# A change to a kernel

A Trainium2 kernel in raw Bass. Each change is traced through the code before it is run; then its result is given, and at the end why.

## The inputs

From the reference program:

~~~python
D_MODEL = 1024
BATCH = 1
SEQ = 512
DEPTH = 2
N_A = DEPTH // 2
N_B = DEPTH - N_A
N_VRES = max(N_A - 1, 0)
HEAD_DIM = 64
N_HEADS = D_MODEL // HEAD_DIM
D_FF = 4 * D_MODEL
DECAY_LORA = 64
AAA_LORA = 64
MV_LORA = 32
GATE_LORA = 160
Q_BLOCK = 128
N_MOD = 6
NORM_EPS = 1e-6
GN_EPS = 64e-5
L2_EPS = 1e-12
CTX_LEN = 256
GRID_W = 64
N_MIXERS = 2
EXPAND = 2
D_INNER = EXPAND * D_MODEL
MLSTM_HEADS = 4
MLSTM_HEAD_DIM = D_INNER // MLSTM_HEADS
CHUNK = 64
CONV_K = 3
FOURIER_GROUPS = 8
FOURIER_GROUP_DIM = D_INNER // FOURIER_GROUPS
N_MLSTM_LAYERS = (DEPTH + 1) // 2
N_FOURIER_LAYERS = DEPTH // 2
LAST_MLSTM = ((DEPTH - 1) // N_MIXERS) * N_MIXERS
EPS = 1e-6
H = MLSTM_HEADS
DH = MLSTM_HEAD_DIM
_drawn_inputs = setup_inputs
def setup_inputs(seed=0):
    out = dict(first_inputs(seed))
    for name, value in second_inputs(seed + 1).items():
        if name != "x":
            out[name + "_2"] = value
    return out
def setup_inputs(seed=0):
    import zlib
    import numpy as np
    out = dict(_drawn_inputs(seed))
    spreads = {}
    factors = {'rw_w1': 8.0,
     'rw_w2': 8.0,
     'rw_kk': 3.925,
     'rw_ka': 3.745,
     'rw_lnw': 4.175,
     'rw_lnb': 6.234,
     'kv_norm_g': 8.0,
     'kv_mod_b': 8.0,
     'kv_kg': 8.0,
     'fx_qg': 8.0,
     'm_conv_b_2': 2.97,
     'm_b_i_2': 8.0}
    for name, (base, spread) in spreads.items():
        noise = np.random.default_rng([zlib.crc32(name.encode()), seed]).standard_normal(out[name].shape)
        drawn = base * np.exp(spread * noise) if base else spread * noise
        out[name] = __import__('jax').numpy.asarray(drawn.astype(out[name].dtype))
    for name, factor in factors.items():
        out[name] = (out[name] * factor).astype(out[name].dtype)
    return out
~~~

## The kernel

This version passes the check below. Parts that the changes do not touch are left out, as marked.

~~~python
from contextlib import ExitStack
import numpy as np
import concourse.bass as bass
from concourse import mybir
F32 = mybir.dt.float32
F32R = mybir.dt.float32r
ACT = mybir.ActivationFunctionType
ALU = mybir.AluOpType
AX = mybir.AxisListType
ds = bass.ds
P = 128
T = 512
D = 1024
KT = D // P
# ... lines 15 to 17 left out
E2 = 2048
ET = E2 // P
CH = 64
NC = T // CH
BLK = 2048
RAW, SPL = 2, 2
COND_TURN = 12
# ... lines 25 to 31 stand in the diff
    return np.ascontiguousarray(np.asarray(v).reshape(-1, P).T)
def blocks(w, width=256, kt=8):
    w = np.asarray(w)
    rows, n = w.shape
    b = w.reshape(rows // (P * kt), kt, P, n // width, width).transpose(3, 0, 2, 1, 4)
    b = b.reshape(-1, P, kt * width)
    out = np.zeros((b.shape[0], P, BLK), w.dtype)
# ... lines 39 to 44 left out
def stream(x):
    def mlp(i):
        up, down = x["mlp_up"][i], x["mlp_down"][i]
# ... lines 48 to 71 left out
    seq += [("split", f"mlp0_{j}", b) for j, b in enumerate(mlp(0))]
# ... lines 73 to 79 left out
    seq += [("split", f"mlp1_{j}", b) for j, b in enumerate(mlp(1))]
    w_in = x["m_w_in_2"][0]
    wif = np.asarray(x["m_w_if_2"][0])
    for h in range(4):
        c = slice(512 * h, 512 * (h + 1))
# ... lines 85 to 104 left out
def vectors(x):
# ... lines 106 to 125 left out
    bias = np.zeros((P, 1), np.float32)
# ... lines 127 to 140 left out
    up, upi = same * (i[:, None] < i[None]), same * (i[:, None] <= i[None])
# ... lines 142 to 159 left out
def layout(x):
    seq = stream(x)
    vec, con = vectors(x), constants()
# ... lines 163 to 172 left out
    vat, cat = {}, {}
    for table, parts in ((vat, vec), (cat, con)):
# ... lines 175 to 185 left out
class Engine:
    def __init__(self, book, name):
        self.book, self.name, self.latest = book, name, None
        self.made, self.took = {}, {}
    def up(self, sem):
        self.made[sem] = self.made.get(sem, 0) + 1
        self.latest = sem
        return sem, 1
    def up16(self, sem):
        self.made[sem] = self.made.get(sem, 0) + 16
        self.latest = sem
        return sem, 16
# ... lines 198 to 201 left out
    def last(self):
        return self.latest, self.book.base.get(self.latest, 0) + self.made[self.latest]
    def need(self, sem, k=1):
        self.took[sem] = self.took.get(sem, 0) + k
        return sem, self.book.base.get(sem, 0) + self.took[sem]
# ... lines 207 to 212 left out
    def loop(self, e, n, body):
# ... lines 214 to 226 left out
        self.nc, self.ctx, self.base, self.sems = nc, ctx, {}, {}
        self.engines = [Engine(self, n) for n in ("pe", "act", "dve", "pool", "sp")]
    def sem(self, name):
        if name not in self.sems:
            self.sems[name] = self.ctx.enter_context(self.nc.semaphore(name))
        return self.sems[name]
# ... lines 233 to 237 left out
def program(nc, A, out, plan, vat, cat, stop=None):
    ctx = ExitStack()
    with ctx:
        book = Book(nc, ctx)
        PE, AC, VE, GP, SP = book.engines
        sem = book.sem
        def fixed(name, shape, dt=F32):
            return ctx.enter_context(nc.sbuf_tensor(name, shape, dt))
# ... lines 246 to 252 left out
        vec = fixed("vec_sb", [P, A["vec"].shape[1]])
# ... lines 254 to 267 left out
        def tiles(name, at, n=None, dt=F32, shape=None):
            shape = shape or [P, n, T]
            words = int(np.prod(shape[1:]))
            assert at * T + words <= NT * T, (name, at, words, NT)
            if name not in named:
                named[name] = nc.alloc_sbuf_tensor_at(name, shape, dt, offset=off0 + at * 2048)
            return named[name]
        ps = ctx.enter_context(nc.psum_tensor("ps", [P, 8, 512], F32))
        def V(name, i=None, n=1):
            at, width = vat[name]
            return vec[:, at:at + width] if i is None else vec[:, at + i:at + i + n]
        def C(name):
            at, width = cat[name]
            return con[:, at:at + width]
        ident, ones, head = C("ident"), C("ones"), C("head")
        raws = [kind for kind, _, n in plan for _ in range(n)]
        seqno, firsts, n_split, n_raw = [], {}, 0, 0
        for kind, name, n in plan:
# ... lines 286 to 300 left out
        def load_weights(sp, upto):
            upto = min(upto, len(raws))
            while sent["dma"] < upto:
# ... lines 304 to 313 left out
                def one(k, i):
# ... lines 315 to 327 left out
        def split_weights(pool, upto):
            upto = min(upto, n_split)
            while sent["pool"] < upto:
# ... lines 331 to 337 left out
                def one(k, i):
# ... lines 339 to 427 left out
        def norm_act(e, src, bank_no, shift=None, n=T, hi=None):
# ... lines 429 to 433 left out
            e.activation(rms[:, 0, :n], ps[:, bank_no, :n], ACT.Sqrt, bias=C("epsn"),
                         scale=1.0 / D).then_inc(*AC.up(sem("rms")))
            if hi is not None:
                for k in range(KT):
                    e.wait_ge(*AC.need(sem("scaled")))
                    e.activation(hi(k), nt[:, k % 2, :n], ACT.Identity,
                                 bias=shift(k)).then_inc(*AC.up(sem("rounded")))
        def norm_dve(e, src, gain, shift=None, n=T, hi=None, lo=None, plain=None):
# ... lines 442 to 496 left out
                def _(sp):
                    for j, b in enumerate(bufs):
                        n = int(np.prod(b.shape[1:]))
                        sp.dma_start(out[:, j * 4096:j * 4096 + n], b[:].rearrange("p k c -> p (k c)")).then_inc(*SP.up16(sem("dbg")))
                        sp.wait_ge(*SP.need(sem("dbg"), 16))
        x_sb = tiles("x", 0, KT)
# ... lines 503 to 506 left out
                sp.dma_start(vec[:], A["vec"]).then_inc(*SP.up16(sem("vec_loaded")))
# ... lines 508 to 514 left out
            def _(pool):
                for k, name in enumerate(LAGGED):
                    pool.memset(started[:, k:k + 1], 0.0).then_inc(*GP.up(sem(name)))
                split_weights(pool, ahead("mod0")[1])
            @block.scalar
            def _(act):
                act.wait_ge(*AC.need(sem("vec_loaded"), 16))
                act.activation(cact[:], V("c"), ACT.Silu).then_inc(*AC.up(sem("cond")))
                act.activation(cact3[:].rearrange("p c k -> p (c k)"), V("c3"),
                               ACT.Silu).then_inc(*AC.up(sem("cond")))
            @block.tensor
            def _(pe):
                pe.wait_ge(*PE.need(sem("cond"), 2))
                cond_blocks(pe, "mod0", cact[:].rearrange("p (k c) -> p k c", c=1), 1, ps[:, 7, :])
            @block.vector
            def _(dve):
                dve.wait_ge(w_cond, firsts["mod0"][1] + 8)
                dve.wait_ge(*VE.need(sem("vec_loaded"), 16))
                dve.tensor_tensor(mod[0][:, :16], ps[:, 7, :16], V("modb0", 0, 16), ALU.add).then_inc(*VE.up(sem("dve")))
# ... lines 534 to 537 left out
            def _(dve):
                dve.memset(hpad[:, :, 0:1], 0.0).then_inc(*VE.up(sem("dve")))
                gains(dve, 0, V("nmix0"), mod[0][:, 8:16])
                norm_dve(dve, lambda k: x_sb[:, k], lambda k: coef[:, 0, k:k + 1], lambda k: mod[0][:, k:k + 1],
                         plain=lambda k: hpad[:, k, 1:])
            @block.scalar
            def _(act):
                norm_act(act, lambda k: x_sb[:, k], 7)
            @block.tensor
            def _(pe):
                norm_pe(pe, 7)
# ... lines 549 to 557 left out
        with nc.Block() as block:
            names = ("wr", "w1", "a1", "wk", "wv", "w2a2", "g1")
            @block.sync
            def _(sp):
                load_weights(sp, ahead(*names)[0])
            @block.gpsimd
            def _(pool):
                split_weights(pool, ahead(*names)[1])
# ... lines 566 to 582 left out
            def _(dve):
# ... lines 584 to 604 left out
                for n in range(2):
                    rr = slice(64 * n, 64 * n + 64)
# ... lines 607 to 612 left out
            def _(act):
# ... lines 614 to 629 left out
                for n, func in enumerate((ACT.Tanh, ACT.Copy)):
                    rr = slice(64 * n, 64 * n + 64)
# ... lines 632 to 654 left out
        t1, t2, t3, t4 = (work(f"t{j}", shape=[P, T]) for j in range(1, 5))
# ... lines 656 to 683 left out
        with nc.Block() as block:
            @block.sync
            def _(sp):
                load_weights(sp, ahead("ada0c")[0])
# ... lines 688 to 716 left out
            def _(pe):
                n_act, n_dve = WKV_ACT, WKV_DVE
                def turn_of(e, i, conditions=COND_TURN):
# ... lines 720 to 874 left out
            def _(act):
# ... lines 876 to 878 left out
                def turn_of(e, i):
# ... lines 880 to 887 left out
                    for half in range(2):
# ... lines 889 to 892 left out
                        for name, to in (("BT", bt), ("AT", xav), ("KT", kt), ("A2", a2), ("A2T", a2t), ("AV", xav),
                                         ("A4", ad), ("A4T", adt), ("A8", a2), ("TD", a2t), ("M", ad), ("MT", adt),
                                         ("M2", a2), ("FG", fg)):
                            for g in range(2):
# ... lines 897 to 907 left out
                                if name in ("AT", "AV"):
                                    src = src.rearrange("p (c t) -> p c t", c=2)
# ... lines 910 to 922 left out
            def _(dve):
# ... lines 924 to 926 left out
                def turn_of(e, i):
                    b = wkv_bank
                    kx, rx, vx, wx, ax = (tile_of(z, i) for z in (k_sb, r_sb, v_sb, w_sb, a_sb))
                    def step(o, s=chain):
                        o.then_inc(*VE.up(s))
                        e.wait_ge(*VE.last())
# ... lines 933 to 953 left out
                    for half in range(2):
                        for h in range(2):
                            rr, tc = slice(64 * h, 64 * h + 64), slice(256 * half, 256 * half + 256)
# ... lines 957 to 966 left out
                        def src(name, g, n=256):
# ... lines 968 to 970 left out
                        def add(name, g, to, other):
# ... lines 972 to 1004 left out
                            taken(e.tensor_scalar(st[:, (c + 1) % 2], ps[:, b["S", half, c], :P], wc[:, tl:tl + 1],
                                                  None, ALU.mult))
# ... lines 1007 to 1046 left out
            def _(sp):
                load_weights(sp, ahead(*names)[0])
            @block.gpsimd
            def _(pool):
                split_weights(pool, ahead(*names)[1])
            @block.tensor
            def _(pe):
                block_of(pe, firsts["g2"][1], 0, sgh, sgl, 2, D)
                pe.wait_ge(*PE.need(sem("x_ready"), KT))
                linear(pe, "wo", hh, hl)
            @block.scalar
            def _(act):
                for k in range(KT):
                    act.wait_ge(*AC.need(acc_free[k % NACC]))
                    act.activation(hh[:, k], yg[:, k % 2], ACT.Copy).then_inc(*AC.up(sem("rounded")))
                act.dma_start(x_sb[:], A["xT"]).then_inc(*AC.up16(sem("x_again")))
# ... lines 1063 to 1100 left out
                def _(dve):
                    norm_dve(dve, lambda k: x_sb[:, k], lambda k: coef[:, gain_no, k:k + 1],
                             lambda k: shift[:, k:k + 1], hi=lambda k: hh[:, k], lo=lambda k: hl[:, k])
                @block.scalar
                def _(act):
                    norm_act(act, lambda k: x_sb[:, k], 7, lambda k: shift[:, k:k + 1], hi=lambda k: hh[:, k])
                @block.tensor
                def _(pe):
                    norm_pe(pe, 7)
# ... lines 1110 to 1118 left out
                def _(sp):
                    load_weights(sp, ahead(*names)[0])
                @block.gpsimd
                def _(pool):
                    split_weights(pool, ahead(*names)[1])
# ... lines 1124 to 1183 left out
            def _(sp):
                load_weights(sp, ahead(*names)[0])
            @block.gpsimd
            def _(pool):
                split_weights(pool, ahead(*names)[1])
            @block.tensor
            def _(pe):
                linear(pe, "kvk", hh, hl)
                block_of(pe, firsts["kvf"][1], 0, hh, hl, KT, P)
                for j in range(4):
                    tokens_of(pe, firsts["kvv"][1] + j, 0, hh, hl)
# ... lines 1195 to 1233 left out
            def _(sp):
                load_weights(sp, ahead("fq")[0])
            @block.gpsimd
            def _(pool):
                split_weights(pool, ahead("fq")[1])
            @block.tensor
            def _(pe):
                linear(pe, "fq", hh, hl)
# ... lines 1242 to 1256 left out
        with nc.Block() as block:
# ... lines 1258 to 1281 left out
            def _(act):
# ... lines 1283 to 1289 left out
                act.activation(qk_rms[:], ps[:, 5:7, :64], ACT.Sqrt, bias=C("epsn"),
                               scale=1.0 / 64).then_inc(*AC.up(sem("qk_rms")))
# ... lines 1292 to 1297 left out
            def _(dve):
                dve.wait_ge(*VE.need(sem("f_turned")))
                dve.tensor_copy(ftok[:], ps[:, 7, :64].rearrange("p (t h) -> p t h", h=16)).then_inc(*VE.up(sem("dve")))
                dve.wait_ge(*VE.need(sem("qk_rms")))
                dve.reciprocal(qk_rms[:], qk_rms[:]).then_inc(*VE.up(sem("qk_inverse")))
# ... lines 1303 to 1317 left out
        with nc.Block() as block:
            @block.tensor
            def _(pe):
# ... lines 1321 to 1326 left out
                def scores(e, i, n, free=None):
                    h, t = items[n]
                    rr = slice(64 * h, 64 * h + 64)
# ... lines 1330 to 1341 left out
                def values(e, i, h):
                    rr = slice(64 * h, 64 * h + 64)
# ... lines 1344 to 1350 left out
                def turn_of(e, i, more=True):
# ... lines 1352 to 1369 left out
            def _(act):
                def select(e, i):
                    for h in range(2):
                        src = ident[:16, ds(2 * i + h, 1)] if not isinstance(i, int) else ident[:16, 2 * i + h:2 * i + h + 1]
# ... lines 1374 to 1381 left out
                def turn_of(e, i, more=True):
# ... lines 1383 to 1399 left out
            def _(dve):
# ... lines 1401 to 1403 left out
                def step(e, o, s=chain):
                    o.then_inc(*VE.up(s))
                    e.wait_ge(*VE.last())
# ... lines 1407 to 1429 left out
                def gate(e, i, h):
                    rr = slice(64 * h, 64 * h + 64)
                    e.wait_ge(*VE.need(sem("o_done")))
                    step(e, e.tensor_tensor(otile[rr], ps[rr, 6], one_of(g_sb, i)[rr], ALU.mult), sem("o_gated"))
                def turn_of(e, i, more=True):
# ... lines 1435 to 1455 left out
            def _(sp):
                load_weights(sp, ahead("fo")[0])
            @block.gpsimd
            def _(pool):
                split_weights(pool, ahead("fo")[1])
            @block.tensor
            def _(pe):
                linear(pe, "fo", oh, ol)
            @block.vector
            def _(dve):
                add_to_x(dve, lambda m: mod[1][:, ds(16 + m, 1)])
# ... lines 1467 to 1474 left out
                def _(dve):
                    norm_dve(dve, lambda k: x[:, k], lambda k: g[:, k:k + 1],
                             plain=lambda k: out_tiles[:, k])
                @block.scalar
                def _(act):
                    norm_act(act, lambda k: x[:, k], 7)
                @block.tensor
                def _(pe):
                    norm_pe(pe, 7)
# ... lines 1484 to 1490 left out
        for src, gain_no, shift, part, n in ((x_sb, 5, ada0[:, 0, 0:8], LAT, T), (ctx_sb, 6, ada0[:, 1, 0:8],
                                                                                   slice(0, TX), TX)):
# ... lines 1493 to 1495 left out
                def _(dve):
                    norm_dve(dve, lambda k: src[:, k], lambda k: coef[:, gain_no, k:k + 1],
                             lambda k: shift[:, k:k + 1], n=n, hi=lambda k: h2h[:, k, part],
                             lo=lambda k: h2l[:, k, part])
                @block.scalar
                def _(act):
                    norm_act(act, lambda k: src[:, k], 7, lambda k: shift[:, k:k + 1], n=n, hi=lambda k: h2h[:, k, part])
                    if n == T:
                        act.dma_start(ctx_sb[:], A["cT"]).then_inc(*AC.up16(sem("ctx_loaded")))
                        act.wait_ge(*AC.last())
                @block.tensor
                def _(pe):
                    norm_pe(pe, 7, n=n)
# ... lines 1509 to 1515 left out
        d_s = nc.dram_tensor("d_s", (4, P, 6, T), F32, kind="Internal").ap()
        d_v = nc.dram_tensor("d_v", (4, P, 6, T), F32, kind="Internal").ap()
        d_x = nc.dram_tensor("d_x", (4, P, 4, T), F32, kind="Internal").ap()
        d_h = nc.dram_tensor("d_h", (4, P, 4, T), F32, kind="Internal").ap()
# ... lines 1520 to 1522 left out
        with nc.Block() as block:
            names = [f"{n}{h}" for n in ("xm", "q", "k", "gate") for h in range(4)]
            @block.sync
            def _(sp):
                load_weights(sp, ahead(*names)[0])
            @block.gpsimd
            def _(pool):
                split_weights(pool, ahead(*names)[1])
# ... lines 1531 to 1580 left out
            def _(act):
                for j in range(NACC):
                    act.activation(rowt[:, j:j + 1], con[:, 0:1], ACT.Copy).then_inc(*AC.up(acc_taken))
                def two_heads(e, i):
                    for h in range(2):
                        def read_out(dst, n, **kw):
                            b = bank()
                            e.wait_ge(*AC.need(acc_ready))
                            e.activation(dst, ps[:, b, :n], ACT.Copy, **kw).then_inc(*AC.up(acc_taken))
                        def silu(m):
                            e.wait_ge(*AC.need(sem("conv_done")))
                            bias = vec[:, ds(vat["convb"][0] + 4 * (2 * i + h) + m, 1)]
                            settle(e)
                            e.activation(xc[:, m % 2], xc[:, m % 2], ACT.Silu, bias=bias).then_inc(*AC.up(sem("silu")))
                            e.wait_ge(sem("silu"), book.base.get(sem("silu"), 0) + 4 * (2 * i + h) + m + 1)
                            e.dma_start(d_x[ds(2 * i + h, 1), :, m].rearrange("a p t -> (a p) t"),
                                        xc[:, m % 2, LAT]).then_inc(*AC.up16(sem(f"skip_sent{m % 2}")))
                            e.activation(xch[:, m], xc[:, m % 2], ACT.Copy).then_inc(*AC.up(sem("xc_high")))
                        for m in range(4):
                            for t0, n in spans:
                                read_out(xm[:, m, t0:t0 + n], n)
                            if m == 1 and (h or not isinstance(i, int)):
                                e.wait_ge(sem("v_sent"), book.base.get(sem("v_sent"), 0) + 16 * (2 * i + h))
# ... lines 1604 to 1606 left out
                        for to, f in ((qx, 1.0), (kx2, KS)):
                            for m in range(4):
                                for t0, n in spans:
                                    read_out(to[:, m, t0:t0 + n], n, scale=f)
# ... lines 1611 to 1613 left out
                        e.dma_start(d_v[ds(2 * i + h, 1)].rearrange("a p s t -> (a p) s t"),
                                    vsb[:]).then_inc(*AC.up16(sem("v_sent")))
                        if h or not isinstance(i, int):
                            e.wait_ge(sem("s_sent"), book.base.get(sem("s_sent"), 0) + 16 * (2 * i + h))
# ... lines 1618 to 1620 left out
                        e.dma_start(d_s[ds(2 * i + h, 1)].rearrange("a p s t -> (a p) s t"),
                                    ssb[:]).then_inc(*AC.up16(sem("s_sent")))
                AC.loop(act, 2, two_heads)
                act.wait_ge(sem("v_sent"), book.base[sem("v_sent")] + 64)
                act.wait_ge(sem("s_sent"), book.base[sem("s_sent")] + 64)
                act.wait_ge(sem("skip_sent0"), book.base[sem("skip_sent0")] + 128)
                act.wait_ge(sem("skip_sent1"), book.base[sem("skip_sent1")] + 128)
            @block.vector
            def _(dve):
# ... lines 1630 to 1632 left out
                def two_heads(e, i):
                    for h in range(2):
                        def conv(m):
                            at = vat["convw"][0] + 9 * (4 * (2 * i + h) + m)
                            e.wait_ge(*taken(i, h, 2 * m + 1))
                            if m >= 2 or h or not isinstance(i, int):
                                s_ = sem(f"skip_sent{m % 2}")
                                e.wait_ge(s_, book.base.get(s_, 0) + 16 * (2 * (2 * i + h) + m // 2))
                            first = [True]
                            def tap(kh, kw, dst, src, center=False):
                                w = vec[:, ds(at + 3 * kh + kw, 1)]
                                if not first[0]:
                                    e.wait_ge(*VE.last())
                                if center:
                                    o = e.tensor_scalar(dst, src, w, None, ALU.mult)
                                else:
                                    o = e.scalar_tensor_tensor(dst, src, w, dst, ALU.mult, ALU.add)
# ... lines 1650 to 1658 left out
                            for kh, kw in taps:
                                r0, r1 = max(0, 1 - kh), 8 - max(0, kh - 1)
                                c0, c1 = max(0, 1 - kw), 64 - max(0, kw - 1)
                                o = tap(kh, kw, yg_[:, r0:r1, c0:c1],
                                        zg[:, r0 + kh - 1:r1 + kh - 1, c0 + kw - 1:c1 + kw - 1])
# ... lines 1664 to 1678 left out
                        e.tensor_tensor(gacc[:, :TX], gacc[:, :TX], ps[:, 4, :TX], ALU.add).then_inc(*VE.up(chain))
                        e.tensor_tensor(gacc[:, LAT], gacc[:, LAT], ps[:, 5],
                                        ALU.add).then_inc(*VE.up(sem("gates_read")))
                        e.wait_ge(*VE.last())
                VE.loop(dve, 2, two_heads)
        gz, gl = tiles("gz", 55, shape=[P, TA]), tiles("gl", 57, shape=[P, TA])
        li, lf, bcum, gdir, mrun = (tiles(n, 59 + 3 * j, shape=[4, 2, TA]) for j, n in enumerate(
# ... lines 1686 to 1695 stand in the diff
                act.activation(gl[:], gz[:], ACT.Abs).then_inc(*AC.up(sem("gl")))
                act.wait_ge(*AC.last())
                act.activation(gl[:], gl[:], ACT.Exp, scale=-1.0).then_inc(*AC.up(sem("gl")))
                act.wait_ge(*AC.last())
                act.activation(gl[:], gl[:], ACT.Ln, bias=1.0).then_inc(*AC.up(sem("gl")))
            @block.vector
            def _(dve):
                def step(o, s=None):
                    o.then_inc(*VE.up(s or sem("dve")))
                    dve.wait_ge(*VE.last())
                step(dve.tensor_scalar(gz[:], gacc[:], V("bif", 0), None, ALU.add), sem("gz_ready"))
# ... lines 1707 to 1710 left out
                def ordered(dst, src, d, parts=((0, TX), (TX, TA))):
                    for a, b in parts:
                        view = src[:, a:b]
                        step(dve.tensor_copy(dst[:, a:b], view[:, ::-1] if d else view))
                for d in range(2):
                    ordered(li[:, d], gz[64 * d:64 * d + 4], d)
                    ordered(lf[:, d], gl[64 * d + 32:64 * d + 36], d)
                    step(dve.tensor_tensor_scan(bcum[:, d], one4[:], lf[:, d], 0.0, ALU.mult, ALU.add))
                    step(dve.tensor_tensor(gdir[:, d], li[:, d], bcum[:, d], ALU.subtract))
                    step(dve.tensor_tensor_scan(mrun[:, d], gdir[:, d], gdir[:, d], 0.0, ALU.max, ALU.max))
                    step(dve.tensor_tensor(li[:, d], bcum[:, d], mrun[:, d], ALU.add))
                    ordered(gnat[:, d], gdir[:, d], d)
                    for dst, src in ((nmax, mrun), (nm, li)):
                        view = src[:, d, LAT]
                        step(dve.tensor_scalar(dst[:, d], view[:, ::-1] if d else view, -1.0, None, ALU.mult),
                             sem("gate_rows"))
                dve.wait_ge(*VE.need(sem("g_turned")))
                dve.tensor_copy(gcol[:].rearrange("p d s h -> p (d s h)"), ps[:, 7, :48]).then_inc(*VE.up(sem("dve")))
            @block.tensor
            def _(pe):
                pe.wait_ge(*PE.need(sem("gate_rows"), 4))
                for d in range(2):
                    for s in range(6):
# ... lines 1734 to 1747 stand in the diff
            return (P * (s - 2), T) if d == 0 else (0, P * (s - 1))
        parts = [(s, d) for s in range(6) for d in range(2)]
        phase_start()
# ... lines 1751 to 1881 stand in the diff
        gt_, yz = tiles("gt_", 64, 4), tiles("yz", 68, 4)
        def gated(e, func, free=None):
            for j in range(4):
                b = bank()
                for w in free(j) if free else ():
                    e.wait_ge(*w)
                e.wait_ge(*AC.need(acc_ready))
                e.activation(gt_[:, j], ps[:, b], func).then_inc(*AC.up(acc_free[b]))
        phase_start()
        with nc.Block() as block:
            names = ("o",)
            @block.sync
            def _(sp):
# ... lines 1895 to 1901 stand in the diff
            @block.gpsimd
            def _(pool):
                split_weights(pool, ahead("o")[1])
            @block.tensor
            def _(pe):
                linear(pe, "o", h2h, h2l, tokens=((TX, T),))
            @block.scalar
            def _(act):
                AC.loop(act, 4, lambda e, i: gated(e, ACT.Sigmoid, lambda j: AC.again(sem(f"gt_used{j}"))))
            @block.vector
            def _(dve):
# ... lines 1913 to 1915 left out
                def four(e, i):
                    for j in range(4):
# ... lines 1918 to 1921 left out
                        e.scalar_tensor_tensor(y, one_of(skip_sb, 4 * i + j), vec[:, ds(vat["skip"][0] + 4 * i + j, 1)],
                                               y, ALU.mult, ALU.add).then_inc(*VE.up(sem("dve")))
                VE.loop(dve, 4, four)
        def silu_phase(name, xhi, xlo, **kw):
            phase_start()
            with nc.Block() as block:
                @block.sync
                def _(sp):
                    load_weights(sp, ahead(name)[0])
                @block.gpsimd
                def _(pool):
                    split_weights(pool, ahead(name)[1])
                @block.tensor
                def _(pe):
                    linear(pe, name, xhi, xlo, **kw)
                @block.scalar
                def _(act):
                    def four(e, i):
                        gated(e, ACT.Silu)
                        for j in range(4):
                            e.wait_ge(*AC.need(sem(f"gated{j}")))
                            settle(e)
                            e.activation(one_of(yh, 4 * i + j), yz[:, j], ACT.Copy).then_inc(*AC.up(sem("y_high")))
                    AC.loop(act, 4, four)
                @block.vector
                def _(dve):
# ... lines 1948 to 1957 left out
                    VE.loop(dve, 4, four)
        def wide_out(name, gate):
            phase_start()
            with nc.Block() as block:
                @block.sync
                def _(sp):
                    load_weights(sp, ahead(name)[0])
                @block.gpsimd
                def _(pool):
                    split_weights(pool, ahead(name)[1])
                @block.tensor
                def _(pe):
# ... lines 1970 to 1976 left out
                    PE.loop(pe, 2, pair)
                @block.vector
                def _(dve):
                    add_to_x(dve, gate)
# ... lines 1981 to 1983 left out
        wide_out("mo", lambda m: ada0[:, 0, ds(16 + m, 1)])
# ... lines 1985 to 1991 left out
        with nc.Block() as block:
# ... lines 1993 to 1996 left out
            def _(sp):
                sp.dma_start(dch[:].rearrange("p a c -> p (a c)"), A["dch"]).then_inc(*SP.up16(sem("dch_in")))
                sp.dma_start(dtok[:].rearrange("p a b c -> p (a b c)"), A["dtok"]).then_inc(*SP.up16(sem("dtok_in")))
                load_weights(sp, ahead("fu")[0])
            @block.gpsimd
            def _(pool):
                split_weights(pool, ahead("fu")[1])
# ... lines 2004 to 2043 left out
            def _(act):
                for j in range(NACC):
                    act.activation(rowt[:, j:j + 1], con[:, 0:1], ACT.Copy).then_inc(*AC.up(f_taken))
# ... lines 2047 to 2066 left out
            def _(sp):
                sp.dma_start(out, res[:]).then_inc(*SP.up16(sem("out_written")))
                sp.wait_ge(*SP.need(sem("out_written"), 16))
def kernel(**inputs):
# ... lines 2071 to 2073 left out
    arrays, plan, vat, cat = layout(x)
    nc = bacc.Bacc("TRN2", target_bir_lowering=False, num_devices=1)
    A = {n: nc.dram_tensor(n, a.shape, F32, kind="ExternalInput").ap() for n, a in arrays.items()}
# ... lines 2077 to 2081 left out
~~~

## The check

Each version is built for the chip and then run in the instruction-level simulator with its race detector on. The run must end, and the outputs must be finite and agree with the reference within bounds. A version can fail by a data race, a semaphore race, a deadlock, NaN or inf, wrong values, a read of memory that it has not written, or a refusal by the build. The simulator fills memory that was never written with NaN and refuses most reads of bytes that still belong to an earlier tile. The race detector takes semaphore waits and drains, with what follows from them, as order. Queue order serves between TensorE's matmuls and transposes, except in the row-tile case below; on another engine it does not order a compute instruction's write after an earlier compute instruction's read, whatever the distance. It also counts as data races, when nothing orders them, two engines on one PSUM bank and 32-partition quadrant, reads included; two matmuls from different row tiles of one tiling mode into one bank and quadrant; and two Pool instructions in which different Q7 cores both read or both write the same 16 partitions, the cores being counted from each operand's start partition. A wait on an engine's compute instruction covers its earlier compute instructions. Most reads of SBUF or PSUM bytes last written under another tensor's name are refused, padding included.

## Change 1, to the kernel above

~~~diff
--- before.py
+++ after.py
@@ -25,7 +25,7 @@
 NACC = 4
 LAGGED = (*(f"acc_free{b}" for b in range(NACC)), "mat_by_act", "mat_by_dve", "mid_ready", "qk_sum", "qk_sum",
           "o_gated", "gates_read", "v_sent", "s_sent", "skip_sent0",
-          "skip_sent1", "s_used", "v_used", "gt_used0", "gt_used1", "gt_used2", "gt_used3")
+          "skip_sent1", "gt_used0", "gt_used1", "gt_used2", "gt_used3")
 HALF = 0.6065306597126334
 NORM_EPS, GN_EPS = 1e-6, 64e-5
 def cols(v):
@@ -1686,10 +1686,16 @@
             ("li", "lf", "bcum", "gdir", "mrun")))
         one4 = tiles("one4", 50, shape=[4, TA])
         gnat = tiles("gnat", 32, shape=[4, 2, TA])
-        nmax, nm = tiles("nmax", 35, shape=[4, 2, T]), tiles("nm", 37, shape=[4, 2, T])
+        nrow = tiles("nrow", 35, shape=[36, 2, T])
+        nmax, nm = nrow[0:4], nrow[32:36]
+        d_keep = nc.dram_tensor("d_keep", (P, KT, T), F32, kind="Internal").ap()
         gcol = fixed("gcol", [P, 2, 6, 4])
         phase_start()
         with nc.Block() as block:
+            @block.sync
+            def _(sp):
+                sp.dma_start(d_keep, x_sb[:]).then_inc(*SP.up16(sem("x_kept")))
+                sp.wait_ge(*SP.need(sem("x_kept"), 16))
             @block.scalar
             def _(act):
                 act.wait_ge(*AC.need(sem("gz_ready")))
@@ -1734,14 +1740,14 @@
                         o = pe.transpose(ps[:, 7, 24 * d + 4 * s:24 * d + 4 * s + 4], gnat[:, d, P * s:P * s + P],
                                          ident[:4, :4])
                 o.then_inc(*PE.up(sem("g_turned")))
-        sld, vld = tiles("sld", 40, 6), tiles("vld", 46, 6)
-        swf, swr = tiles("swf", 52, 6), tiles("swr", 58, 6)
-        mb = tiles("mb", 64, 2)
-        em = tiles("em", 66, 2)
-        wt = tiles("wt", 68, 2)
-        hb = tiles("hb", 70, 4)
-        sel = tiles("sel", 39, shape=[4, T])
-        sw = (swf, swr)
+        sld, vld, pp = tiles("sld", 40, 6), tiles("vld", 46, 6), tiles("pp", 64, 6)
+        sw = tiles("swf", 52, 6), tiles("swr", 58, 6)
+        mb = tiles("mb", 32, 2)
+        em = tiles("em", 6, 2)
+        wt, hsq = tiles("wt", 4, 2), tiles("hsq", 38, 2)
+        dev = tiles("dev", 34, 1)
+        hb = tiles("hb0", 0, 4), tiles("hb1", 70, 4)
+        HM = 4
         def region(d, s):
             if s < 2:
                 return 0, T
@@ -1751,131 +1757,192 @@
         with nc.Block() as block:
             @block.sync
             def _(sp):
-                def turn_of(e, i):
-                    if not isinstance(i, int) or i:
-                        e.wait_ge(sem("s_used"), book.base.get(sem("s_used"), 0) + i)
-                    e.dma_start(sld[:], d_s[ds(i, 1)].rearrange("a p s t -> (a p) s t")).then_inc(*SP.up16(sem("s_in")))
-                    if not isinstance(i, int) or i:
-                        e.wait_ge(sem("v_used"), book.base.get(sem("v_used"), 0) + i)
-                    e.dma_start(vld[:], d_v[ds(i, 1)].rearrange("a p s t -> (a p) s t")).then_inc(*SP.up16(sem("v_in")))
-                SP.loop(sp, 4, turn_of)
+                for i in range(HM):
+                    if i:
+                        sp.wait_ge(*SP.need(sem("sw_ready"), len(parts)))
+                    sp.dma_start(sld[:], d_s[i]).then_inc(*SP.up16(sem("s_in")))
+                    for m in range(4):
+                        if i:
+                            sp.wait_ge(*SP.need(sem("h_done")))
+                        sp.dma_start(vld[:, :, P * m:P * m + P],
+                                     d_v[i, :, :, P * m:P * m + P]).then_inc(*SP.up16(sem(f"v_in{m}")))
             @block.tensor
             def _(pe):
-                def turn_of(e, i):
-                    for n in range(4):
-                        e.wait_ge(*PE.need(sem("sel_ready")))
-                        e.matmul(ps[:, n], ones[:4], sel[:], start=True, stop=True).then_inc(*PE.up(sem("spread")))
-                    for s, d in parts:
-                        t0, t1_ = region(d, s)
-                        e.wait_ge(*PE.need(sem("sw_ready")))
-                        o = e.matmul(ps[:, 4 + d, t0:t1_], ones, sw[d][:, s, t0:t1_], start=s == 0, stop=s == 5)
+                def spread(i, n):
+                    if n == 0 and i >= 2:
+                        pe.wait_ge(*PE.need(sem("h_dev")))
+                    if n >= 2:
+                        pe.wait_ge(*PE.need(sem("spread_taken")))
+                    rr = slice(32 * (n // 2), 32 * (n // 2) + 4)
+                    one = ident[rr, 32 * (n // 2) + i:32 * (n // 2) + i + 1].broadcast_to([4, P])
+                    pe.matmul(ps[:, 6 + n % 2], one, nrow[rr, n % 2], start=True, stop=True).then_inc(*PE.up(sem("spread")))
+                def sums(i, some):
+                    for s, d in some:
+                        t0, t1 = region(d, s)
+                        if i and (s, d) == (0, 0):
+                            pe.wait_ge(*PE.need(sem("den_abs"), 2))
+                        pe.wait_ge(*PE.need(sem("sw_ready")))
+                        o = pe.matmul(ps[:, 4 + d, t0:t1], ones, sw[d][:, s, t0:t1], start=s == 0, stop=s == 5)
                         if s == 5:
                             o.then_inc(*PE.up(sem("den")))
-                    e.wait_ge(*PE.need(sem("p_ready2"), 6))
-                    e.wait_ge(*PE.need(sem("v_in"), 16))
+                def values(m):
+                    pe.wait_ge(*PE.need(sem(f"v_in{m}"), 16))
+                    for s in range(6):
+                        if m == 0:
+                            pe.wait_ge(*PE.need(sem("p_ready2")))
+                        o = pe.matmul(ps[:, m], vld[:, s, P * m:P * m + P], pp[:, s], start=s == 0, stop=s == 5)
+                    o.then_inc(*PE.up(sem("h_done")))
+                for n in range(4):
+                    spread(0, n)
+                sums(0, parts)
+                for i in range(HM):
+                    more = i + 1 < HM
+                    if more:
+                        spread(i + 1, 0)
+                        spread(i + 1, 1)
+                    values(0)
+                    if more:
+                        spread(i + 1, 2)
+                        spread(i + 1, 3)
+                    values(1)
+                    if more:
+                        sums(i + 1, parts[:6])
+                    values(2)
+                    if more:
+                        sums(i + 1, parts[6:])
+                    values(3)
+                    pe.wait_ge(*(PE.need(sem("spread_taken"), 2) if more else PE.need(sem("h_dev"))))
                     for m in range(4):
-                        for s in range(6):
-                            t1_ = region(1, s)[1]
-                            o = e.matmul(ps[:, m, :t1_], vld[:, s, P * m:P * m + P], swr[:, s, :t1_], start=s == 0,
-                                         stop=s == 5)
-                            if t1_ < T:
-                                e.matmul(ps[:, m, t1_:], vld[:, s, P * m:P * m + P], swf[:, s, t1_:], start=False,
-                                         stop=False)
-                        o.then_inc(*PE.up(sem("v_used") if m == 3 else sem("h_done")))
-                    for m in range(4):
-                        e.wait_ge(*PE.need(sem("h_taken")))
-                        o = e.matmul(ps[:, 6], ones, hb[:, m], start=m == 0, stop=m == 3)
+                        pe.wait_ge(*PE.need(sem("h_taken")))
+                        o = pe.matmul(ps[:, 6], ones, hb[i % 2][:, m], start=m == 0, stop=m == 3)
                     o.then_inc(*PE.up(sem("h_sum")))
                     for m in range(4):
-                        e.wait_ge(*PE.need(sem("h_squared")))
-                        e.matmul(ps[:, 7], ones, wt[:, m % 2], start=m == 0,
-                                 stop=m == 3).then_inc(*PE.up(sem("h_square_used")))
-                PE.loop(pe, 4, turn_of)
+                        pe.wait_ge(*PE.need(sem("h_squared")))
+                        pe.matmul(ps[:, 7], ones, hsq[:, m % 2], start=m == 0,
+                                  stop=m == 3).then_inc(*PE.up(sem("h_square_used")))
             @block.scalar
             def _(act):
-                def turn_of(e, i):
-                    for n in range(4):
-                        e.wait_ge(*AC.need(sem("spread")))
-                        if n < 2:
-                            e.activation(mb[:, n], ps[:, n], ACT.Copy).then_inc(*AC.up(sem("spread_taken")))
-                        else:
-                            e.activation(em[:, n - 2], ps[:, n], ACT.Exp).then_inc(*AC.up(sem("spread_taken")))
-                    for n, (s, d) in enumerate(parts):
-                        t0, t1_ = region(d, s)
-                        e.wait_ge(*AC.need(sem("w_log")))
-                        e.activation(wt[:, n % 2, t0:t1_], wt[:, n % 2, t0:t1_],
-                                     ACT.Exp).then_inc(*AC.up(sem("w_exp")))
+                def spread_taken(n):
+                    act.wait_ge(*AC.need(sem("spread")))
+                    if n < 2:
+                        act.activation(mb[:, n], ps[:, 6 + n], ACT.Copy).then_inc(*AC.up(sem("spread_taken")))
+                    else:
+                        act.activation(em[:, n - 2], ps[:, 4 + n], ACT.Exp).then_inc(*AC.up(sem("spread_taken")))
+                def exps(a, b):
+                    for n in range(a, b):
+                        t0, t1 = region(parts[n][1], parts[n][0])
+                        act.wait_ge(*AC.need(sem("w_log")))
+                        act.activation(wt[:, n % 2, t0:t1], wt[:, n % 2, t0:t1], ACT.Exp).then_inc(*AC.up(sem("w_exp")))
+                def magnitudes():
                     for d in range(2):
-                        e.wait_ge(*AC.need(sem("den")))
-                        e.activation(mb[:, d], ps[:, 4 + d], ACT.Abs).then_inc(*AC.up(sem("den_abs")))
+                        act.wait_ge(*AC.need(sem("den")))
+                        act.activation(mb[:, d], ps[:, 4 + d], ACT.Abs).then_inc(*AC.up(sem("den_abs")))
+                def result(i, m):
+                    if m == 0 and i >= 2:
+                        act.wait_ge(*AC.need(sem("h_sent"), 16))
+                    act.wait_ge(*AC.need(sem("h_done")))
+                    act.activation(hb[i % 2][:, m], ps[:, m], ACT.Copy).then_inc(*AC.up(sem("h_taken")))
+                def send(i):
+                    act.wait_ge(*AC.need(sem("h_normed")))
+                    act.dma_start(d_h[i], hb[i % 2][:]).then_inc(*AC.up16(sem("h_sent")))
+                for n in range(4):
+                    spread_taken(n)
+                exps(0, 12)
+                magnitudes()
+                for i in range(HM):
+                    more = i + 1 < HM
+                    if more:
+                        act.wait_ge(*AC.need(sem("divisors")))
+                        spread_taken(0)
+                        spread_taken(1)
+                        exps(0, 4)
+                    result(i, 0)
+                    if more:
+                        act.wait_ge(*AC.need(sem("p_ready2"), 6))
+                        spread_taken(2)
+                        spread_taken(3)
+                        exps(4, 12)
+                    if i:
+                        send(i - 1)
+                    result(i, 1)
+                    result(i, 2)
+                    if more:
+                        magnitudes()
+                    result(i, 3)
                     for m in range(4):
-                        e.wait_ge(*AC.need(sem("v_used") if m == 3 else sem("h_done")))
-                        e.activation(hb[:, m], ps[:, m], ACT.Copy).then_inc(*AC.up(sem("h_taken")))
-                    for m in range(4):
-                        e.wait_ge(*AC.need(sem("h_centred")))
+                        act.wait_ge(*AC.need(sem("h_centred")))
                         if m >= 2:
-                            e.wait_ge(*AC.need(sem("h_square_used")))
-                        e.activation(wt[:, m % 2], hb[:, m], ACT.Square).then_inc(*AC.up(sem("h_squared")))
-                    e.wait_ge(*AC.need(sem("h_square_used"), 2))
-                    e.activation(mb[:, 0], ps[:, 7], ACT.Sqrt, bias=C("epsn"),
-                                 scale=1.0 / 512).then_inc(*AC.up(sem("h_dev")))
-                    e.wait_ge(*AC.need(sem("h_normed")))
-                    e.dma_start(d_h[ds(i, 1)].rearrange("a p m t -> (a p) m t"), hb[:]).then_inc(*AC.up16(sem("h_sent")))
-                    e.wait_ge(*AC.need(sem("h_sent"), 16))
-                AC.loop(act, 4, turn_of)
+                            act.wait_ge(*AC.need(sem("h_square_used")))
+                        act.activation(hsq[:, m % 2], hb[i % 2][:, m], ACT.Square).then_inc(*AC.up(sem("h_squared")))
+                    act.wait_ge(*AC.need(sem("h_square_used"), 2))
+                    act.activation(dev[:, 0], ps[:, 7], ACT.Sqrt, bias=C("epsn"),
+                                   scale=1.0 / 512).then_inc(*AC.up(sem("h_dev")))
+                send(HM - 1)
+                act.wait_ge(*AC.need(sem("h_sent"), 32))
             @block.vector
             def _(dve):
-                def turn_of(e, i):
-                    def step(o, s=None):
-                        o.then_inc(*VE.up(s or sem("dve")))
-                        e.wait_ge(*VE.last())
-                    for n in range(4):
-                        src = (nmax, nm)[n // 2][:, n % 2]
-                        step(e.tensor_scalar(sel[:], src, ident[:4, ds(i, 1)], None, ALU.mult), sem("sel_ready"))
-                        e.wait_ge(*VE.need(sem("spread_taken")))
-                    e.wait_ge(*VE.need(sem("s_in"), 16))
+                def step(o, s=None):
+                    o.then_inc(*VE.up(s or sem("dve")))
+                    dve.wait_ge(*VE.last())
+                def weights(i):
+                    dve.wait_ge(*VE.need(sem("spread_taken"), 2))
+                    dve.wait_ge(*VE.need(sem("s_in"), 16))
                     def log_weight(n):
                         s, d = parts[n]
-                        t0, t1_ = region(d, s)
-                        e.tensor_scalar(wt[:, n % 2, t0:t1_], mb[:, d, t0:t1_], gcol[:, d, s, ds(i, 1)], 0.0, ALU.add,
-                                        ALU.min).then_inc(*VE.up(sem("w_log")))
+                        t0, t1 = region(d, s)
+                        dve.tensor_scalar(wt[:, n % 2, t0:t1], mb[:, d, t0:t1], gcol[:, d, s, i:i + 1], 0.0, ALU.add,
+                                          ALU.min).then_inc(*VE.up(sem("w_log")))
                     log_weight(0)
                     for n, (s, d) in enumerate(parts):
-                        t0, t1_ = region(d, s)
+                        t0, t1 = region(d, s)
                         if n + 1 < len(parts):
                             log_weight(n + 1)
-                        e.wait_ge(*VE.need(sem("w_exp")))
+                        dve.wait_ge(*VE.need(sem("w_exp")))
                         if s >= 2:
                             diag = slice(P * (s - 2), P * (s - 1))
-                            step(e.tensor_tensor(wt[:, n % 2, diag], wt[:, n % 2, diag], C(("fwd", "rev")[d]), ALU.mult))
-                        step(e.tensor_tensor(sw[d][:, s, t0:t1_], wt[:, n % 2, t0:t1_], sld[:, s, t0:t1_], ALU.mult),
+                            step(dve.tensor_tensor(wt[:, n % 2, diag], wt[:, n % 2, diag], C(("fwd", "rev")[d]), ALU.mult))
+                        step(dve.tensor_tensor(sw[d][:, s, t0:t1], wt[:, n % 2, t0:t1], sld[:, s, t0:t1], ALU.mult),
                              sem("sw_ready"))
+                def divisors():
+                    dve.wait_ge(*VE.need(sem("spread_taken"), 2))
                     for d in range(2):
-                        e.wait_ge(*VE.need(sem("den_abs")))
-                        step(e.tensor_tensor(em[:, d], em[:, d], mb[:, d], ALU.max))
-                        step(e.reciprocal(em[:, d], em[:, d]), sem("s_used") if d else None)
+                        dve.wait_ge(*VE.need(sem("den_abs")))
+                        step(dve.tensor_tensor(em[:, d], em[:, d], mb[:, d], ALU.max))
+                        step(dve.reciprocal(em[:, d], em[:, d]), sem("divisors") if d else None)
+                def divided(last_values):
+                    if last_values:
+                        dve.wait_ge(*VE.need(sem("h_done"), 4))
                     for s in range(6):
-                        for d in range(2):
-                            t0, t1_ = region(d, s)
-                            e.tensor_tensor(sw[d][:, s, t0:t1_], sw[d][:, s, t0:t1_], em[:, d, t0:t1_],
-                                            ALU.mult).then_inc(*VE.up(sem("dve")))
-                        e.wait_ge(*VE.last())
-                        both = slice(0, T) if s < 2 else slice(P * (s - 2), P * (s - 1))
-                        e.tensor_tensor(swr[:, s, both], swr[:, s, both], swf[:, s, both],
-                                        ALU.add).then_inc(*VE.up(sem("p_ready2")))
-                    e.wait_ge(*VE.need(sem("h_sum")))
+                        f0, r1 = region(0, s)[0], region(1, s)[1]
+                        step(dve.tensor_tensor(pp[:, s, f0:], sw[0][:, s, f0:], em[:, 0, f0:], ALU.mult))
+                        if f0:
+                            dve.tensor_tensor(pp[:, s, :f0], sw[1][:, s, :f0], em[:, 1, :f0],
+                                              ALU.mult).then_inc(*VE.up(sem("dve")))
+                        step(dve.tensor_tensor(sw[1][:, s, f0:r1], sw[1][:, s, f0:r1], em[:, 1, f0:r1], ALU.mult))
+                        dve.tensor_tensor(pp[:, s, f0:r1], pp[:, s, f0:r1], sw[1][:, s, f0:r1],
+                                          ALU.add).then_inc(*VE.up(sem("p_ready2")))
+                def normed(i):
+                    dve.wait_ge(*VE.need(sem("h_dev")))
+                    step(dve.reciprocal(dev[:, 0], dev[:, 0]))
                     for m in range(4):
-                        e.scalar_tensor_tensor(hb[:, m], ps[:, 6], -1.0 / 512, hb[:, m], ALU.mult,
-                                               ALU.add).then_inc(*VE.up(sem("h_centred")))
-                    e.wait_ge(*VE.need(sem("h_dev")))
-                    step(e.reciprocal(mb[:, 1], mb[:, 0]))
+                        o = dve.scalar_tensor_tensor(hb[i % 2][:, m], hb[i % 2][:, m], V("lnw2", 4 * i + m),
+                                                     dev[:, 0], ALU.mult, ALU.mult)
+                        o.then_inc(*VE.up(sem("h_normed") if m == 3 else sem("dve")))
+                weights(0)
+                divisors()
+                for i in range(HM):
+                    divided(i > 0)
+                    if i:
+                        normed(i - 1)
+                    if i + 1 < HM:
+                        weights(i + 1)
+                        divisors()
+                    dve.wait_ge(*VE.need(sem("h_sum")))
                     for m in range(4):
-                        o = e.scalar_tensor_tensor(hb[:, m], hb[:, m], vec[:, ds(vat["lnw2"][0] + 4 * i + m, 1)],
-                                                   mb[:, 1], ALU.mult, ALU.mult)
-                        if m == 3:
-                            o.then_inc(*VE.up(sem("h_normed")))
-                    e.wait_ge(*VE.last())
-                VE.loop(dve, 4, turn_of)
+                        dve.scalar_tensor_tensor(hb[i % 2][:, m], ps[:, 6], -1.0 / 512, hb[i % 2][:, m], ALU.mult,
+                                                 ALU.add).then_inc(*VE.up(sem("h_centred")))
+                    dve.wait_ge(*VE.last())
+                normed(HM - 1)
         y_sb = tiles("y_sb", 32, 16)
         skip_sb = tiles("skip_sb", 48, 16)
         yh, yl = tiles("yh", 48, 16, F32R), tiles("yl", 32, 16, F32R)
@@ -1895,7 +1962,9 @@
                 for h in range(4):
                     sp.dma_start(y_sb[:, 4 * h:4 * h + 4], d_h[h]).then_inc(*SP.up16(sem(f"y_in{h}")))
                     sp.dma_start(skip_sb[:, 4 * h:4 * h + 4], d_x[h]).then_inc(*SP.up16(sem(f"skip_in{h}")))
+                sp.dma_start(x_sb[:], d_keep).then_inc(*SP.up16(sem("x_back")))
                 load_weights(sp, ahead("o")[0])
+                sp.wait_ge(*SP.need(sem("x_back"), 16))
                 for h in range(4):
                     sp.wait_ge(*SP.need(sem(f"y_in{h}"), 16))
                     sp.wait_ge(*SP.need(sem(f"skip_in{h}"), 16))
~~~

### Trace

1. The hunks, in order.
 - `LAGGED` loses `s_used` and `v_used`.
 - `nmax`, `nm` become partitions 0:4 and 32:36 of `nrow`, slots 35-36. A new SP block copies `x_sb` to DRAM `d_keep`, semaphore `x_kept`.
 - Tiles move: `pp` 64-69, `mb` 32-33, `em` 6-7, `wt` 4-5, `hsq` 38-39, `dev` 34, `hb0` 0-3, `hb1` 70-73. `sel` goes.
 - The head phase is unrolled over `HM = 4` heads and pipelined. Spreads use PSUM banks 6 and 7, denominators 4 and 5, values 0-3. Semaphores include `spread`, `spread_taken`, `divisors`, `v_in0..3`.
 - The next phase reloads `x_sb` from `d_keep`, semaphore `x_back`.

2. Do the new slots collide? `hb0`, `wt`, `em` fill 0-7, which are the eight slots of `x_sb`. SP waits `sem("x_kept"), 16` in the earlier block, so the data is in DRAM before they are written. `mb` and `dev` cover 32-34, the bytes of `gnat` (1536 words, three slots), whose transposes belong to the earlier block. `nrow` 35-36, `hsq` 38-39, `sld` 40-45, `vld` 46-51, `swf` 52-57, `swr` 58-63, `pp` 64-69, `hb1` 70-73 are disjoint. On return, `x_sb` is rewritten under its own name and `x_back` is waited for 16. This closes.

3. Are the removed semaphores still waited on? The lines with `s_used` and `v_used` waits and increments are all removed; the replacements are `sw_ready` and `h_done` on SP. Nothing printed remains.

4. Is the new spread matmul legal? For n = 0, 1 the operands are `ident[0:4, i]` broadcast to 128 columns and `nrow[0:4, n]`; for n = 2, 3 they start at partition 32. Both operands share the start partition, 0 or 32, so they lie in row tiles 0 and 32. `nmax` and `nm` are views of `nrow`, both written in the gates phase. The column 32 + i within rows 32:36 selects row i. The values are right.

5. How do the spreads order against their readers? Spread n writes `ps[:, 6 + n % 2]`. So n = 0 and n = 2 share bank 6, and n = 1 and n = 3 share bank 7, from different row tiles. The guard is `if n >= 2: pe.wait_ge(*PE.need(sem("spread_taken")))`, and `need` adds 1 to `took` each time.
 Head 0: spread(0,2) waits for 1, meaning ACT has read n = 0. Spread(0,3) waits for 2. Both are right. ACT then makes increments 3 and 4, which PE has not taken.

6. Head 1, by hand. PE issues spread(1,0) into bank 6, spread(1,1) into bank 7, then `values(0)`, then spread(1,2). Its wait now asks for 3. ACT's increments 3 and 4 came from `spread_taken(2)` and `spread_taken(3)` of head 0; the read of spread(1,0) is increment 5. So the wait of 3 is met by head 0's reads, and spread(1,3) by increment 4. The intended thresholds would be 5 and 6. Is there another order that covers it?

7. What else stands between spread(1,0) and spread(1,2)? `values(0)` waits on `v_in0` and six `p_ready2`. The `v_in0` of head 0 depends on nothing from ACT. `p_ready2` comes from `divided(0)` on DVE, which follows `divisors()`. The last ACT instructions DVE has waited on there are head 0's `den_abs` and increments up to 4 of `spread_taken`. DVE asks for 6 only in `weights(1)`, after `divided(0)`.
 ACT's head-1 read is `act.activation(mb[:, n], ps[:, 6 + n], ACT.Copy)`, issued after the `divisors` wait. It runs concurrently with `divided(0)`, and PE takes no semaphore that ACT raises after it before spread(1,2).
 So ACT's read of bank 6 and PE's write of bank 6, all four quadrants, are unordered. The same holds for bank 7 between `spread_taken(1)` and spread(1,3).

8. Does queue order help inside PE? Spread(1,0) is at row tile 0 and spread(1,2) at row tile 32, both in the 32-row mode, into one bank. The Trainium skill's PSUM page says software must synchronise different row tiles into one bank, so queue order does not close this either. The chain that should close it is ACT's wait on `spread` followed by PE's wait on `spread_taken`, and that is the one counting two too low.

9. Does the lag repeat? After `values(3)` of head 0, PE takes 2 more, reaching 6 where 8 have been made. Each later turn but the last takes 4 and makes 4. Head 2's spread(2,2) waits for 7 while its partner read is increment 9. The lag of two persists for heads 1, 2 and 3.
 The wait of 6 before `h_sum` writes bank 6 is also two low, but there `sums(1, ...)` waits on all twelve `sw_ready`. Those follow `w_exp` from `exps(4, 12)`, which ACT issues after `spread_taken(3)`. That place is covered.

10. Could the build or a deadlock come earlier? ACT in head 0 waits `divisors`, reads two spreads, runs `exps(0, 4)` with DVE's `weights(1)`, then `result(0, 0)` after PE's `values(0)`. PE then does spreads 2 and 3, `values(1)`, six sums, `values(2)`. DVE's `log_weight(4)` precedes its wait for `w_exp` 3, and ACT resumes at `exps(4, 12)` after `result(0, 0)`. `magnitudes()` follows `result(0, 2)`, and PE has the remaining sums next. No cycle appears. Head 1's `send(0)` waits for `h_normed`, which DVE's `normed(0)` raises before `weights(2)`.

11. The remaining buffers. `em` is overwritten by ACT after `p_ready2` 6, and `mb` after `divisors`. `pp` is overwritten after `h_done` 4. `sld` reloads after twelve `sw_ready`, and each quarter of `vld` after its own `h_done`. `hb` reuse at head 2 waits on `h_sent`. For `pp`, at s = 3: f0 = 128, r1 = 256; `pp[128:]`, then `[:128]`, then the sum on 128:256. All columns are filled, and all these waits suffice.

12. Weighing. The one fault is the threshold on `spread_taken`, first met at spread(1,2) in bank 6. In time ACT's read would likely be over while DVE still divides, so values may come out right, yet no wait orders the pair, on any schedule. A detector that goes by waits should report it between PE's write and ACT's read, or between the two row tiles. Both are data races on PSUM, so the forecast is a data race.

Verdict before the run: it fails with a data race (chance of passing: 7 in 100).

### Result

The version failed with a data race.

~~~text
PsumBankConflict: PSUM bank conflict (core 0): PE WRITE(ps) and the earlier Activation READ(ps) both use PSUM bank 6, partitions 0-31, and nothing orders them: the earlier instruction is Activation instruction #1428 and engine PE is only synchronized with Activation instructions through #1427.
Prior Instruction I-15000 : ACT Activation wait:S[spread]>=5 out=[dt.float32@mb_14584_set:[[1024, 128], [1, 512]]] in=[dt.float32@ps_set+3072:[[4096, 128], [1, 512]], 0, 1, 0] func=ActivationFunctionType.Copy  update:S[spread_taken]++1
Current Instruction I-14677 :  PE Matmult wait:S[spread_taken]>=3 out=[dt.float32@ps_set+3072:[[4096, 128], [1, 512]]] in=[dt.float32@nrow_14475_set+32768:[[1024, 4], [1, 512]], dt.float32@con_sb_set+57473:[[1795, 4], [0, 128]]] start_tensor_calc=True stop_tensor_calc=True tile_size=(32, 128) tile_position=(32, 0)  update:S[spread]++1
~~~

## Trying a fix

Step 6 found it: the message's PE write is `spread(1, 2)` waiting for `spread_taken` 3, and ACT instruction #1428, waiting for `spread` 5, raises 5. Consuming increments 3 and 4 once, after `sums(0, parts)`, also cures `spread(1, 3)`, step 9's later heads and the wait before `h_sum`.

~~~diff
--- before.py
+++ after.py
@@ -1796,4 +1796,5 @@
                     spread(0, n)
                 sums(0, parts)
+                pe.wait_ge(*PE.need(sem("spread_taken"), 2))
                 for i in range(HM):
                     more = i + 1 < HM
~~~

PE now holds 4 before head 1, so `spread(1, 2)` and `spread(1, 3)` wait for 5 and 6, and the wait before `h_sum` reaches 8; later heads repeat this by fours. ACT raises 3 and 4 before `exps(0, 12)`, and 5 and 6 before `result(0, 0)`, so no cycle arises. The last head takes no surplus. A second fault hidden in the new pipeline or a left-out line is the remaining risk. Chance of passing: 85 in 100.

The patched version passed the check.

The run confirms, in the simulator and not on a chip, that consuming increments 3 and 4 clears the race. The patch cures the count and gives up no overlap, since PE's last `sw_ready` wait already follows both. That it "also cures" the wait before `h_sum` overstates the case: the count there was two low, but by step 9 the read was already covered, so there was no race to cure. No other printed place needs mending.

## Why change 1 failed

The rule is the one on the Trainium skill's PSUM page: two engines on one bank and quadrant need a semaphore, because the hardware does not arbitrate. Before the change, each spread of a head had its own bank, and DVE took one `spread_taken` before making the next `sel_ready`, on which PE waited.

On a chip the hazard is real: an overlap raises a collision, and a late ACT would copy the wrong row.

The trace in hindsight. Steps 5 to 7 decided it, and they hold. Step 9 gave the lag for the later heads rightly as well.

Step 12 left open whether the ACT read or the other row tile would be named; the message names the ACT read. Step 10's `w_exp` 3 holds only when counted from 0: `log_weight(4)` comes after DVE's wait for the third `w_exp` of the head and before its wait for the fourth. The patched version bears out the conclusions of steps 10 and 11, in the simulator only. Step 2's 1536 words for `gnat` rest on `TA`, whose line is left out.

To carry over. When a semaphore loop is unrolled and pipelined, total the increments made and taken before the first trip and compare each wait with the number of the exact read it must follow; untaken prologue increments let later waits pass early, which is a race wherever no other wait orders the pair.
